# A change to a kernel

A Trainium2 kernel in raw Bass. Each change is traced through the code before it is run; then its result is given, and at the end why.

## The inputs

From the reference program:

~~~python
D_MODEL = 1024
BATCH = 1
SEQ = 512
DEPTH = 1
CHUNK = 64
HEAD_DIM = 64
N_HEADS_FOX = 8
N_HEADS_CHUNK = 8
WIDTH_FOX = N_HEADS_FOX * HEAD_DIM
WIDTH_CHUNK = N_HEADS_CHUNK * HEAD_DIM
LEFT_CHUNKS = 8
BAND_CHUNKS = LEFT_CHUNKS + 1
REL_CLIP = 128
Q_BLOCK = 128
D_FF = 2816
CONV_WIDTH = 3
LN_EPS = 1e-5
N_MOD = 6
PROJ_SIZES = (WIDTH_FOX, WIDTH_FOX, WIDTH_FOX, N_HEADS_FOX,
              WIDTH_CHUNK, WIDTH_CHUNK, WIDTH_CHUNK, D_MODEL, D_MODEL)
PROJ_COLS = sum(PROJ_SIZES)
N_META = 16
EPS = 1e-6
ATT_HEADS = 8
ATT_KV_HEADS = 2
ATT_HEAD_DIM = 64
WINDOW = 128
WINDOW_CHUNKS = WINDOW // CHUNK
GLA_HEADS = 4
GLA_DK = 64
GLA_DV = 128
GLA_GATE_RANK = 16
GLA_GATE_TEMP = 16.0
ATT_Q = ATT_HEADS * ATT_HEAD_DIM
ATT_KV = ATT_KV_HEADS * ATT_HEAD_DIM
GLA_QK = GLA_HEADS * GLA_DK
GLA_V = GLA_HEADS * GLA_DV
SPLITS = (ATT_Q, ATT_KV, ATT_KV, GLA_QK, GLA_QK, GLA_V, GLA_V, GLA_GATE_RANK, D_MODEL, D_MODEL)
_drawn_inputs = setup_inputs
def setup_inputs(seed=0):
    out = dict(first_inputs(seed))
    for name, value in second_inputs(seed + 1).items():
        if name != "x":
            out[name + "_2"] = value
    return out
def setup_inputs(seed=0):
    import zlib
    import numpy as np
    out = dict(_drawn_inputs(seed))
    spreads = {}
    factors = {'rel_bias': 4.532,
     'conv_b': 8.0,
     'b_ada': 5.327,
     'ln1_b': 4.207,
     'ln2_b': 4.463,
     'ffn1_norm_2': 5.965,
     'mix_norm_2': 4.459,
     'gla_gate_b_2': 4.647,
     'gla_out_norm_2': 23.419,
     'att_sinks_2': 64.0,
     'ffn2_norm_2': 21.76}
    for name, (base, spread) in spreads.items():
        noise = np.random.default_rng([zlib.crc32(name.encode()), seed]).standard_normal(out[name].shape)
        drawn = base * np.exp(spread * noise) if base else spread * noise
        out[name] = __import__('jax').numpy.asarray(drawn.astype(out[name].dtype))
    for name, factor in factors.items():
        out[name] = (out[name] * factor).astype(out[name].dtype)
    return out
~~~

## The kernel

This version passes the check below. Parts that the changes do not touch are left out, as marked.

~~~python
from contextlib import ExitStack
import concourse.bass as bass
from concourse import mybir
FP32 = mybir.dt.float32
F32R = mybir.dt.float32r
BF16 = mybir.dt.bfloat16
ACT = mybir.ActivationFunctionType
ALU = mybir.AluOpType
AX = mybir.AxisListType
P = 128
D = 1024
KT = D // P
SEQ = 512
META = 16
TOK = SEQ + META
HALF = TOK // 2
NB = SEQ // P
HEAD = 64
HEADS = 8
CHUNK = 64
D_FF = 2816
FT = D_FF // P
FH = FT // 2
# ... lines 24 to 29 stand in the diff
ADA_LOW = 4
ADA_WOVEN = ADA_FIRST + 2
ADA_BAND = ADA_FIRST + 8
ADA_PAIR = 6
# ... lines 34 to 37 left out
WC = KT * 2 * P
WF = KT // 2 * P
WG = KT * P
WD = FH * P
QSCALE = HEAD ** -0.5
VECS = [("b_ada", ADA), ("conv_w", 3 * 2 * FT), ("conv_b", 2 * FT), ("ln1_g", KT), ("ln1_b", KT),
        ("ln2_g", KT), ("ln2_b", KT), ("ffn1_norm", KT), ("mix_norm", KT), ("ffn2_norm", KT),
        ("final_norm", KT), ("gla_gate_b", 2), ("gla_out_norm", 1), ("sinks", HEADS), ("b_f", 1)]
VEC_AT = {name: sum(w for _, w in VECS[:i]) for i, (name, _) in enumerate(VECS)}
VEC_COLS = sum(w for _, w in VECS)
# ... lines 48 to 52 left out
FRONT = [("Q", 0, 2), ("K", 0, 4), ("V", 0, 0), ("Q", 1, 3), ("K", 1, 5), ("V", 1, 1),
# ... lines 54 to 65 left out
BACK = [("low", 0, 0), ("Q", 0, 72), ("Q", 1, 73), ("KV", 0, 74), ("gq", 0, 75), ("gk", 0, 76), ("gv", 0, 77),
# ... lines 67 to 69 left out
BACK_LEAD = 4
# ... lines 71 to 95 left out
        self.c, self.at, self.words, self.held, self.n = chunk, array_index, words, held, n_batches
def plan():
    stages, c, held, seen = {}, 0, [0, 0], {}
    for name, words, nb in STAGES:
# ... lines 100 to 106 left out
class At:
    def __init__(self, base, step=0, i=0):
        self.base, self.step, self.i = base, step, i
    def __add__(self, k):
        return At(self.base + k, self.step, self.i)
    @property
    def n(self):
        return self.step * self.i + self.base if self.step else self.base
    @property
    def half(self):
        return (self.step // 2) * self.i + self.base // 2 if self.step else self.base // 2
    @property
    def odd(self):
        return self.base % 2
def build_program(nc, wts, wfg, wlow, wdown, wada, cond, vecs, xT, metaT, gate_w, band_rel, cf, cb, cw, cs, out):
    st, words = plan()
    n_chunks = len(words)
    with ExitStack() as ctx:
# ... lines 125 to 127 left out
        def sem(name):
            if name not in sems:
                sems[name] = ctx.enter_context(nc.semaphore(name))
            return sems[name]
        W_raw = sb("W_raw", [P, 2, WC], FP32)
        W_hi = sb("W_hi", [P, 2, WC], F32R)
        with ExitStack() as over:
            W_first = sb("W_first", [P, 2, WC], FP32, over)
        W_lo = sb("W_lo", [P, 2, WC], F32R)
# ... lines 137 to 141 left out
        H_hi = sb("H_hi", [P, KT, TOK], F32R)
        with ExitStack() as over:
            SQ = sb("SQ", [P, KT, TOK], FP32, over)
        H_lo = sb("H_lo", [P, KT, TOK], F32R)
        T = sb("T", [P, 3 * 2 * TOK], FP32)
        V = sb("V", [P, VEC_COLS], FP32)
# ... lines 148 to 153 left out
        one = sb("one", [P, 1], FP32)
        RSC = sb("RSC", [P, NB + 1], FP32)
        stats = sb("stats", [P, 3 * UNITS], FP32)
        stat = stats[:, :].rearrange("p (s t) -> p s t", s=6)
# ... lines 158 to 164 stand in the diff
            G_lo = sb("G_lo", [P, FT, TOK], F32R, over)
        with ExitStack() as over:
            N1 = sb("N1", [P, KT, TOK], FP32, over)
# ... lines 168 to 173 left out
        with ExitStack() as over:
# ... lines 175 to 182 left out
            with ExitStack() as first:
                F = sb("F", [HEADS, 3, SEQ], FP32, first)
# ... lines 185 to 209 left out
        with ExitStack() as over:
# ... lines 211 to 222 left out
            RS = sb("RS", [P, TOK], FP32, over)
# ... lines 224 to 240 left out
        PS = ctx.enter_context(nc.psum_tensor("PS", [P, 8, 512], FP32))
        w_loaded = [sem("w_loaded0"), sem("w_loaded1")]
        w_hi, w_lo = sem("w_hi"), sem("w_lo")
        w_used = sem("w_used")
# ... lines 245 to 252 left out
        def halves(tile, tok):
            return tile.rearrange("p (a t) -> p a t", a=1 if tok == SEQ else 2)
# ... lines 255 to 286 left out
        def back_bank(b, m):
            return 2 * (b % 2) + m
        def back_halves(b):
            return PS[:, back_bank(b, 0):back_bank(b, 0) + 2, 0:HALF]
        def score_bank(t):
            return PS[:, 4 + t % 2, :]
        TURNED, PVOUT = 6, 7
# ... lines 294 to 306 left out
        class Norm:
# ... lines 308 to 310 left out
            def sem(self, what):
                return sem(f"{self.family}_{what}")
# ... lines 313 to 343 left out
            def outs(self, bank):
# ... lines 345 to 362 left out
        LN_IN, LN_1, LN_MID, LN_2, RMS_1, RMS_MIX, RMS_2, RMS_OUT = norms
# ... lines 364 to 379 left out
        def square_tile(k):
            slot = (k - 1) % 3 + 1 if k else 0
# ... lines 382 to 394 left out
        def retire(ins, s, b):
            return ins.then_inc(psum_free[b.odd], 1)
# ... lines 397 to 407 left out
        def walk(eng, split, s, n, per, body, after_first=None, ahead=False):
            end = s.c + n * per
            after = words[end] if end < n_chunks else 0
            def chunks_of_round(i, step, size_after, skip=False):
                for k in range(per):
                    nxt = At(s.c + k + 1, step, i)
                    size = s.words[0] if k < per - 1 else size_after
# ... lines 415 to 436 left out
        def _(sp):
# ... lines 438 to 469 left out
            def load_ada(g):
                t0, t1 = ADA_GROUPS[g]
# ... lines 472 to 496 left out
        def _(pool):
# ... lines 498 to 509 left out
            pool.wait_ge(sem("f_pv"), 2 * HEADS)
            small_load(X[:, :, META:TOK], xT, "x_again")
            small_load(X[:, :, 0:META], metaT, "x_again")
            def low_parts(n, source):
                for k in range(KT):
                    pool.wait_ge(*n.reach("rounded", k + 1))
                    hi = H_hi[:, k, n.at:n.at + n.tok].bitcast(FP32)
                    pool.wait_ge(sem("pair_whole"), k + 1)
                    nc.gpsimd.tensor_tensor(H_lo[:, k, n.at:n.at + n.tok], source(k), hi, ALU.subtract).then_inc(n.sem("done"), 1)
            low_parts(LN_MID, lambda k: N1[:, k, 0:SEQ])
            pool.wait_ge(w_used, st["back"].c)
# ... lines 521 to 526 left out
        def _(pe):
            def mm(*a, **kw):
                return nc.tensor.matmul(*a, **kw)
            def chunk_ready(c):
                pe.wait_ge(w_lo, (c + 1).n)
            def group_free(s, b):
                sm, v = free_at(s, b)
                if not (isinstance(v, int) and v == 0):
                    pe.wait_ge(sm, v)
            def tile_ready(ready, k):
                if ready is not None:
                    pe.wait_ge(*ready(k))
            def normed(n):
# ... lines 540 to 545 stand in the diff
                    a = off + n * stride
                    wh, wl = W_hi[:, slot, a:a + P], W_lo[:, slot, a:a + P]
                    for m, (w, x) in enumerate(((wh, act_hi), (wh, act_lo), (wl, act_hi))):
                        for o, (t0, tn) in outs:
                            last = mm(o, w, x[:, k, t0:t0 + tn], start=start and n == 0 and m == 0,
                                      stop=stop and n == len(ks) - 1 and m == 2)
                return last
            def token_tile(o, tok0, slot, off, stride, n_cols, ready=None):
                for k in range(KT):
                    tile_ready(ready, k)
# ... lines 556 to 564 left out
            def project(s, c, b, tok, at, act_hi=H_hi, act_lo=H_lo, tiles=2, ready=None, within_first=None,
# ... lines 566 to 568 left out
                if ready is not None:
# ... lines 570 to 577 left out
                    last.then_inc(w_used, 1)
# ... lines 579 to 589 left out
                last.then_inc(w_used, 1)
# ... lines 591 to 624 left out
            def front_values(phase):
                n, g, pair, _, i0 = unit(phase * NB)
# ... lines 627 to 708 left out
            def win_scores(t):
# ... lines 710 to 716 left out
                prev, own, _ = win_blocks(i)
# ... lines 718 to 726 left out
            def win_output(phase):
                c = phase % 2 * 2 * P
                outs = [PS[rows_of(half), PVOUT, c:c + 2 * P] for half in range(2)]
# ... lines 730 to 852 left out
            def down_last(s):
                def products(part, half, first, n):
                    ks = range(FH * half + first, FH * half + first + n)
# ... lines 856 to 880 left out
            def win_steps():
                for t in range(WIN_STEPS):
                    v = t - 3
                    if t == 1:
# ... lines 885 to 887 left out
                        for n in range(NB + 1):
                            t0 = META + n * P if n < NB else 0
# ... lines 890 to 903 left out
                            pe.wait_ge(sem("gate_raw"), 2)
# ... lines 905 to 919 left out
            def gla_keys():
# ... lines 921 to 923 left out
                for m in range(2):
                    for n in range(NB + 1):
                        t0 = META + n * P if n < NB else 0
# ... lines 927 to 939 left out
            def gla_scores(m):
# ... lines 941 to 944 left out
                for n in range(NB):
                    for hh in range(2):
                        r, t0 = rows_of(hh), META + n * P
# ... lines 948 to 950 left out
            def gla_out(m):
                bank = 6 - 2 * m
                pe.wait_ge(sem("am_ready"), 2 * m + 2)
                for n in range(NB):
# ... lines 955 to 957 left out
                    for c in (2 * n, 2 * n + 1):
                        for hh in range(2):
                            r, t0 = rows_of(hh), META + c * CHUNK
# ... lines 961 to 987 left out
            def back_tokens(s, k, b, blocks, off, n_cols, out_of):
# ... lines 989 to 991 left out
                for blk in blocks:
                    tok0 = META + blk * P if blk < NB else 0
                    for kt in range(KT):
                        a = kt * 2 * P + off
                        wh, wl = W_hi[:, c.odd, a:a + n_cols], W_lo[:, c.odd, a:a + n_cols]
                        xh, xl = H_hi[:, kt, tok0:tok0 + P], H_lo[:, kt, tok0:tok0 + P]
                        for m, (x, w) in enumerate(((xh, wh), (xh, wl), (xl, wh))):
                            if count % 2 == 0:
                                yield
# ... lines 1001 to 1010 stand in the diff
                        for half in range(2):
# ... lines 1012 to 1018 stand in the diff
                    def of(kt):
                        a = kt * stride + off
# ... lines 1021 to 1029 stand in the diff
                            last.then_inc(sem("back_part"), 1)
                elif what == "KV":
                    last = yield from back_features(s, k, b, weights(0, 2 * P))
                    last.then_inc(sem("back_part"), 1)
                    last = yield from back_features(s, k, b + 1, weights(P, 2 * P))
                elif what == "gv":
                    bank = back_bank(b, 0)
                    last = yield from back_tokens(s, k, b, (NB,), 0, 2 * P, lambda blk: PS[:, bank, 0:2 * P])
                    last.then_inc(sem("back_part"), 1)
                    main = back_bank(b + 1, 0)
                    last = yield from back_tokens(s, k, b + 1, range(NB), 0, 2 * P,
                                                  lambda blk: PS[:, main + blk // 2, blk % 2 * 256:blk % 2 * 256 + 256])
                else:
                    group_free(s, At(b))
                    for m in range(2):
                        for kt in range(KT):
                            wh, wl = weights(m * P, 2 * P)(kt)
                            xh, xl = H_hi[:, kt, META:TOK], H_lo[:, kt, META:TOK]
                            if k == 1 and m == 0 and kt == 5:
                                late_root(RMS_MIX)
                            for n, (w, x) in enumerate(((wh, xh), (wh, xl), (wl, xh))):
                                yield
# ... lines 1052 to 1059 stand in the diff
                        pe.wait_ge(sem("mix_const_loaded"), 48)
                        pe.wait_ge(*RMS_MIX.reach("deviation", 1))
# ... lines 1062 to 1068 stand in the diff
                    for _ in range(WIN_WOVEN[t]):
                        next(dense, None)
                for _ in dense:
                    pass
                dense = (mark for k in range(BACK_FIRST_GLA, len(BACK)) for mark in back_project(s, k))
                for t, _ in enumerate(gla_steps(s)):
                    for _ in range(GLA_WOVEN[t]):
                        next(dense, None)
                for _ in dense:
                    pass
            def merge_one(name, branches, outputs_ready):
                s = st[name]
                with pe.Fori(0, 2) as i:
                    for mp in range(2):
# ... lines 1083 to 1095 left out
                        last.then_inc(w_used, 1)
# ... lines 1097 to 1112 left out
            def down(name, tok, held):
                s = st[name]
                def tiles(i, step, n):
                    for b2 in range(n):
                        b = At(b2, 2 * step, i)
                        for half in range(2):
# ... lines 1119 to 1123 left out
                            ks = range(FH * half, FH * half + FH)
                            feature_tile(outs_of(b, 0, tok, 0), c.odd, 0, P, ks, G_hi, G_lo,
                                         start=half == 0, stop=half == 1).then_inc(w_used, 1)
# ... lines 1127 to 1132 left out
            pe.wait_ge(sem("consts"), 1)
            first_norm()
            first_projections()
            s = st["forget"]
# ... lines 1137 to 1144 stand in the diff
                for _ in front_project(s, k):
                    pass
            pe.wait_ge(sem("const_loaded"), 48)
            dense = (mark for k in range(LEAD, len(FRONT)) for mark in front_project(s, k))
            for t, _ in enumerate(front_steps()):
                for _ in range(WOVEN[t]):
                    next(dense, None)
            for _ in dense:
                pass
            merge_one("merge1", [(O_hi[:, 4 * br:4 * br + 4, :], O_lo[:, 4 * br:4 * br + 4, :]) for br in range(2)],
                      lambda: pe.wait_ge(sem("f_olo"), HEADS))
# ... lines 1156 to 1177 left out
        def _(act):
            def activate(*a, **kw):
                return nc.scalar.activation(*a, **kw)
            def split(c, size, free=False):
                act.wait_ge(w_loaded[c.odd], (c.half + 1) * 16)
                if not free and not (c.step == 0 and c.base < 2):
                    act.wait_ge(w_used, (c + -1).n)
                activate(W_hi[:, c.odd, 0:size], W_raw[:, c.odd, 0:size], ACT.Copy).then_inc(w_hi, 1)
            def used(c):
                act.wait_ge(w_used, (c + 1).n)
            def late_tile(n, k):
# ... lines 1189 to 1191 left out
                activate(H_hi[:, k, n.at:n.at + n.tok], n.src(k), ACT.Copy, scale=n.gain(k)).then_inc(n.sem("rounded"), 1)
# ... lines 1193 to 1237 left out
            def front_steps():
                for t in range(UNITS + 5):
                    u = t - 2
                    if 0 <= u < UNITS:
                        _, _, _, half, i = unit(u)
# ... lines 1243 to 1263 left out
            def front_out(s, k):
                what, g, _ = FRONT[k]
# ... lines 1266 to 1302 left out
            def back_logit():
                act.wait_ge(sem("z_ready"), 1)
                for m in range(2):
                    ins = activate(halves(TA[:, m, :], TOK), PS[:, 4 + 2 * m:6 + 2 * m, 0:HALF], ACT.Identity,
                                   bias=vec("gla_gate_b", m))
                ins.then_inc(sem("gate_raw"), 1)
# ... lines 1309 to 1336 left out
            def win_steps():
                for t in range(WIN_UNITS + 5):
# ... lines 1339 to 1341 left out
                    if 0 <= u < WIN_UNITS:
                        _, _, _, half, i = win_unit(u)
# ... lines 1344 to 1350 left out
                    if t < WIN_UNITS:
                        _, h, _, _, i = win_unit(t)
# ... lines 1353 to 1447 left out
            def up_first(name):
                s = st[name]
                def body(i, step, k):
# ... lines 1451 to 1457 left out
                    for m in range(2):
                        col = i * 2 + (k * FT + m)
                        activate((TA, TB)[k][:, m, 0:SEQ], PS[:, 4 * b.odd + 2 * m, :], ACT.Identity,
                                 bias=vec("conv_b", col), scale=vec("conv_w", col + 2 * 2 * FT)
# ... lines 1462 to 1494 left out
            def first_norm():
# ... lines 1496 to 1503 left out
                for two in range(KT // 2):
# ... lines 1505 to 1507 left out
                    for k in (2 * two, 2 * two + 1):
                        act.wait_ge(*n.reach("rounded", first_step(k, "tile")))
                        activate(H_hi[:, k, META:TOK], N2[:, k, 0:SEQ], ACT.Copy).then_inc(n.sem("rounded"), 1)
            def out_norm():
# ... lines 1512 to 1516 left out
                for part in range(2):
# ... lines 1518 to 1521 left out
                    activate(OUT_DEV[:, two], PS[:, two, 0], ACT.Sqrt, bias=eps_rms[:, :]).then_inc(n.sem("deviation"), 1)
            def pair_norm():
# ... lines 1524 to 1528 left out
                activate(SC[:, C_DEV1, :], SC[:, C_VAR1, :], ACT.Sqrt, bias=eps_ln[:, :]).then_inc(one_.sem("deviation"), 1)
                act.wait_ge(sem("norm_column"), COLUMNS["pair"] + 8)
                activate(SC[:, C_DEV2, :], SC[:, C_VAR2, :], ACT.Sqrt, bias=BS[:, 3:4]).then_inc(one_.sem("deviation"), 1)
                for k in range(KT):
                    act.wait_ge(*one_.reach("scaled", 2 * k + 2))
                    activate(H_hi[:, k, META:TOK], N1[:, k, 0:SEQ], ACT.Identity, bias=two.bias(k)).then_inc(two.sem("rounded"), 1)
                    activate(N1[:, k, 0:SEQ], N1[:, k, 0:SEQ], ACT.Identity, bias=two.bias(k)).then_inc(sem("pair_whole"), 1)
                    activate(one_.src(k), N2[:, k, 0:SEQ], ACT.Identity, bias=one_.bias(k))
            def scale_residual(name, n, per):
                s = st[name]
                def body(i, step, k):
                    if k == 0:
                        if name == "out1":
                            act.wait_ge(sem("x_again"), 32)
                        activate(X[:, bass.ds(i * (KT // n), KT // n), META:TOK], X[:, bass.ds(i * (KT // n), KT // n), META:TOK],
                                 ACT.Copy, scale=ALPHA).then_inc(sem(f"{name}_alpha"), 1)
# ... lines 1545 to 1553 left out
            for at in range(0, P, 32):
                ins = activate(PICK[at:at + HEADS, :], ident[0:HEADS, 0:HEADS], ACT.Copy)
            s = st["first"]
            for k in range(2):
                split(At(k + 2), words[k + 2], free=True)
            for k in range(2):
                front_out(s, k)
            act.wait_ge(w_loaded[0], 48)
# ... lines 1562 to 1569 stand in the diff
            activate(F[:, 1, :], F[:, 1, :], ACT.Ln, bias=one[0:HEADS, :]).then_inc(sem("gate_log"), 1)
            split(At(5), words[5])
            act.wait_ge(sem("fox_scan"), 1)
            for at in (0, HEAD):
                ins = activate(F2[at:at + HEADS, :], F[:, 2, :], ACT.Copy)
# ... lines 1575 to 1598 left out
            for k in range(4):
                split(At(s.c + k + 1), words[s.c + k + 1])
# ... lines 1601 to 1603 left out
                    late_squares(RMS_2, (2 * k, 2 * k + 1))
            up_second("up3", SEQ, RMS_2, (6, 7))
            only_split("down3", 4, 4)
            out_norm()
# ... lines 1608 to 1615 stand in the diff
                dve.wait_ge(w_used, (c + 1).n)
            def late_tile(n, k):
                dve.wait_ge(*n.reach("rounded", k + 1))
                vector.scalar_tensor_tensor(out=H_lo[:, k, n.at:n.at + n.tok], in0=n.src(k), scalar=n.gain(k),
                                            in1=H_hi[:, k, n.at:n.at + n.tok].bitcast(FP32), op0=ALU.mult, op1=ALU.subtract
                                            ).then_inc(n.sem("done"), 1)
            def late_root(n, between=lambda: None):
                for step, (to, by, w) in enumerate(((0, 2, 2), (4, 6, 2), (0, 4, 2), (0, 1, 1))):
# ... lines 1624 to 1630 left out
                vector.reciprocal(RS[:, 0:n.tok], RS[:, 0:n.tok]).then_inc(n.sem("inverse"), 1)
                dve.wait_ge(*n.reach("inverse", 1))
            def add_square(k):
# ... lines 1634 to 1637 left out
                vector.tensor_tensor(square_tile(0), square_tile(0), square_tile(k), ALU.add).then_inc(n.sem("added"), 1)
            def mix_root():
# ... lines 1640 to 1642 left out
                vector.reciprocal(RS[:, :], RS[:, :]).then_inc(n.sem("inverse"), 1)
                dve.wait_ge(*n.reach("inverse", 1))
            def leave(n, k):
                dve.wait_ge(*n.reach("rounded", k + 1))
                hi = H_hi[:, k, n.at:n.at + n.tok].bitcast(FP32)
                lo = H_lo[:, k, n.at:n.at + n.tok]
                if n.bias is None:
                    ins = vector.tensor_tensor(lo, N2[:, k, 0:n.tok], hi, ALU.subtract)
                else:
                    ins = vector.scalar_tensor_tensor(out=lo, in0=N2[:, k, 0:n.tok], scalar=n.bias(k), in1=hi,
                                                      op0=ALU.add, op1=ALU.subtract)
                ins.then_inc(n.sem("done"), 1)
            def norm(n, between=lambda: None, before_scale=lambda: None, after_tile=lambda k: None):
                if n.center:
                    dve.wait_ge(*n.reach("mean", 1))
                    for k in range(KT):
                        vector.tensor_tensor(halves(n.centred(k), n.tok), halves(n.src(k), n.tok), n.spread(4),
                                             ALU.subtract).then_inc(n.sem("centred"), 1)
# ... lines 1661 to 1699 left out
            def front_rest(s, k):
                what, g, _ = FRONT[k]
# ... lines 1702 to 1709 left out
                if what == "Q":
                    ins = vector.scalar_tensor_tensor(out=QL[g][:, :, :], in0=src, scalar=QSCALE,
                                                      in1=QH[g][:, :, :].bitcast(FP32), op0=ALU.mult, op1=ALU.subtract)
                else:
                    ins = vector.tensor_tensor(KR[g][:, :, :], src, KH[g][:, :, :].bitcast(FP32), ALU.subtract)
# ... lines 1715 to 1717 left out
            def band_bias():
# ... lines 1719 to 1721 left out
                vector.tensor_tensor(BAND, BAND, BAND0[:, :].rearrange("p (h o) -> p h o", o=1).to_broadcast([P, HEADS, 2 * P]),
                                     ALU.subtract).then_inc(sem("band_near"), 1)
                dve.wait_ge(sem("band_near"), 2)
                vector.memset(BAND[CHUNK:P, :, P + CHUNK:2 * P], NEG).then_inc(sem("band_bias"), 1)
            def front_dense(s):
                ada = ADA_WOVEN
                for k in range(LEAD, len(FRONT)):
# ... lines 1729 to 1742 left out
                    if k == LEAD + 4:
                        dve.wait_ge(sem("band_hi"), 1)
                        for g in range(2):
                            h = slice(HEADS // 2 * g, HEADS // 2 * (g + 1))
                            vector.tensor_tensor(BAND_lo[g][:, :, :], BAND[:, h, :], BAND_hi[:, h, :].bitcast(FP32), ALU.subtract
                                                 ).then_inc(sem("band_lo"), 1)
                yield STEPS
# ... lines 1750 to 1756 stand in the diff
                b, g = BATCH_OF[k], BACK[k][1]
                bank = back_bank(b, 0)
                vector.tensor_tensor(dst[:, 2 * g:2 * g + 2, :], PS[:, bank:bank + 2, :], root_twice(), ALU.mult).then_inc(sem(done), 1)
# ... lines 1760 to 1762 left out
            def back_query(g):
                dve.wait_ge(sem("att_q_hi"), g + 1)
                vector.scalar_tensor_tensor(out=WQL[:, 2 * g:2 * g + 2, :], in0=GR[:, 2 * g:2 * g + 2, :], scalar=QSCALE,
                                            in1=WQH[:, 2 * g:2 * g + 2, :].bitcast(FP32), op0=ALU.mult, op1=ALU.subtract
                                            ).then_inc(sem("att_q_lo"), 1)
            def back_key(s, k):
                b = BATCH_OF[k]
                dve.wait_ge(sem("back_part"), PART_OF[k])
                vector.tensor_tensor(halves(KT_flat, TOK), back_halves(b), halves(RS[:, :], TOK), ALU.mult).then_inc(sem("att_k_raw"), 1)
                freed(k, "att_k_raw", 1)
            def back_key_low():
                dve.wait_ge(sem("att_k_hi"), 1)
                for at, tok, n in KEY_PIECES:
                    ins = vector.tensor_tensor(KWL[:, at:at + n], KT_flat[:, tok:tok + n], KWH[:, at:at + n].bitcast(FP32), ALU.subtract)
                ins.then_inc(sem("att_k_lo"), 1)
            def back_turned_value(s, k):
                b = BATCH_OF[k]
                used(At(s.c + k))
                vector.tensor_tensor(halves(VT[:, :], TOK), back_halves(b + 1), halves(RS[:, :], TOK), ALU.mult).then_inc(sem("att_v"), 1)
# ... lines 1782 to 1792 left out
            def back_abs():
                dve.wait_ge(sem("gate_raw"), 2)
# ... lines 1795 to 1797 left out
            def back_sums():
                dve.wait_ge(sem("gate_log"), 2)
                dve.wait_ge(sem("gate_min"), 2)
                vector.tensor_tensor(TA[:, :, :], TA[:, :, :], TB[:, :, :], ALU.subtract).then_inc(sem("gate_logsig"), 1)
# ... lines 1802 to 1807 left out
                for m in range(2):
# ... lines 1809 to 1811 left out
                    ins = vector.tensor_tensor(LL[:, m, META:TOK].rearrange("p (n c) -> p n c", c=CHUNK),
# ... lines 1813 to 1815 left out
            def back_decayed(s, k, m):
# ... lines 1817 to 1822 left out
                if BACK[k][0] == "gq":
                    dve.wait_ge(sem("factors"), 3)
                    ins = vector.scalar_tensor_tensor(out=halves(TA[:, m, :], TOK), in0=ps, scalar=HEAD ** -0.5,
                                                      in1=halves(TA[:, m, :], TOK), op0=ALU.mult, op1=ALU.mult)
                else:
                    vector.tensor_tensor(halves(TB[:, m, :], TOK), halves(TB[:, m, :], TOK), ps, ALU.mult)
                    ins = vector.tensor_tensor(halves(LL[:, m, :], TOK), halves(LL[:, m, :], TOK), ps, ALU.mult)
                retire(ins, s, At(b))
            def win_steps():
                for t in range(WIN_UNITS + 6):
# ... lines 1833 to 1838 left out
                    if t < WIN_UNITS:
                        _, h, _, _, i = win_unit(t)
# ... lines 1841 to 1875 left out
            def gla_steps():
                for t in range(GLA_STEPS):
                    if t == 0:
                        vector.memset(AM[:, :, :, :], 0.0).then_inc(sem("am_zero"), 1)
                    if t == 4:
                        dve.wait_ge(sem("kv_ready"), 1)
                        for n in range(GLA_CHUNKS):
                            for m in range(2):
# ... lines 1884 to 1886 left out
                                else:
                                    dve.wait_ge(sem("state_ready"), 2 * (n - 1) + m + 1)
                                    at = META + n * CHUNK - 1
                                    ins = vector.scalar_tensor_tensor(out=S[:, m, n, :], in0=S[:, m, n - 1, :],
# ... lines 1891 to 1933 left out
            def scaled_gate(s, k):
                what, g, _ = BACK[k]
# ... lines 1936 to 1957 left out
            def merge_one(name, m_hi, m_lo):
                s = st[name]
                dve.sem_inc(sem("merged_lo"), 1)
                def body(i, step, k):
# ... lines 1962 to 1964 left out
                    if part == 0:
                        if name == "merge2":
                            used(c)
                            for m in range(2):
                                ins = vector.tensor_tensor(TB[:, m, 0:SEQ], PS[:, 4 * b.odd + 2 * m, :], RS[:, META:TOK], ALU.mult)
# ... lines 1970 to 1976 left out
                    for m in range(2):
                        for br in range(2):
                            tile = (TA, TB)[br][:, m, 0:SEQ]
                            ins = vector.tensor_tensor(tile, tile, PS[:, 4 * b.odd + 2 * m + br, :], ALU.mult)
# ... lines 1981 to 1990 left out
            def residual_sum(name, tiles_per_batch, gain, tok, at):
                s = st[name]
                n, per = (2, 2) if tiles_per_batch == 2 else (4, 4)
                def body(i, step, k):
# ... lines 1995 to 2003 left out
                    for m in range(tiles_per_batch):
# ... lines 2005 to 2007 left out
                        if gain is None:
                            ins = vector.tensor_tensor(halves(x, tok), ps, halves(x, tok), ALU.add)
                        else:
                            g = 0.5 if gain == 0.5 else mod1[:, bass.ds(f + MODCOL[gain], 1)]
                            ins = vector.scalar_tensor_tensor(out=halves(x, tok), in0=ps, scalar=g, in1=halves(x, tok),
# ... lines 2013 to 2180 left out
            def up_first(name):
                s = st[name]
                dve.sem_inc(sem("hidden_prod"), 1)
                def body(i, step, k):
                    b = At(k, step, i)
                    tile = (TA, TB)[k]
                    for tap in (1, 2):
                        for m in range(2):
# ... lines 2189 to 2193 left out
                            ins = vector.scalar_tensor_tensor(
# ... lines 2195 to 2210 left out
            def up_second(name, tok, n):
                s = st[name]
                def body(i, step, k):
                    b = At(k, step, i)
                    used(At(s.c + k, step, i))
                    for m in range(2):
                        ins = vector.tensor_tensor(halves((TA, TB)[k][:, m, 0:tok], tok), pview(b, m, tok),
# ... lines 2218 to 2240 left out
            def first_modulation(g):
# ... lines 2242 to 2246 left out
                vector.tensor_scalar(first_mod(mod1, 1, g), first_mod(mod, 1, g), 1.0, None, ALU.add).then_inc(sem("mod_first"), 1)
                dve.wait_ge(sem("mod_first"), g + 1)
            def first_norm():
                n = LN_IN
                dve.sem_inc(w_lo, 2)
                for j in range(KT // 2):
                    dve.wait_ge(sem(f"x_loaded{j}"), 16)
                    vector.tensor_tensor(N2[:, j, 0:SEQ], n.src(2 * j), n.src(2 * j + 1), ALU.add).then_inc(sem("presummed"), 1)
                dve.wait_ge(*n.reach("mean", 1))
                for k in range(KT):
                    vector.tensor_tensor(n.src(k), n.src(k), PS[:, 4, :], ALU.subtract).then_inc(n.sem("centred"), 1)
# ... lines 2258 to 2275 left out
                for k in range(KT):
                    dve.wait_ge(*n.reach("rounded", first_step(k, "hi")))
                    vector.tensor_tensor(H_lo[:, k, META:TOK], N2[:, k, 0:SEQ], H_hi[:, k, META:TOK].bitcast(FP32), ALU.subtract
                                         ).then_inc(n.sem("done"), 1)
            def modulation(c0, c1, done):
# ... lines 2281 to 2284 left out
                vector.tensor_scalar(mod1[:, c0:c1], mod[:, c0:c1], 1.0, None, ALU.add).then_inc(sem(done), 1)
# ... lines 2286 to 2289 left out
            vector.memset(F2[:, :].bitcast(FP32), 0.0).then_inc(sem("consts"), 1)
            vector.memset(PICK[:, :].bitcast(FP32), 0.0).then_inc(sem("consts"), 1)
            first_norm()
# ... lines 2293 to 2299 stand in the diff
            dve.wait_ge(sem("v_part"), 1)
            vector.tensor_tensor(W_lo[:, 0, WF:WC], W_raw[:, 0, WF:WC], W_hi[:, 0, WF:WC].bitcast(FP32), ALU.subtract)
# ... lines 2302 to 2307 stand in the diff
            take_ada(ADA_FIRST + 1, ADA_WOVEN)
            dve.wait_ge(sem("gate_log"), 1)
            dve.wait_ge(sem("gate_min"), 1)
            vector.tensor_tensor(F[:, 0, :], F[:, 0, :], F[:, 1, :], ALU.subtract).then_inc(sem("gate_logsig"), 1)
            dve.wait_ge(sem("gate_logsig"), 1)
            vector.tensor_tensor_scan(F[:, 2, :], one[0:HEADS, :].to_broadcast([HEADS, SEQ]), F[:, 0, :], 0.0,
                                      ALU.mult, ALU.subtract).then_inc(sem("fox_scan"), 1)
# ... lines 2315 to 2348 left out
            for k in range(4):
                split(At(s.c + k + 1), words[s.c + k + 1])
                used(At(s.c + k))
                for t in (2 * k, 2 * k + 1):
                    x = X[:, t, META:TOK]
                    vector.tensor_tensor(x, PS[:, 4 * (k % 2) + 2 * (t % 2), :], x, ALU.add).then_inc(sem("residual"), 1)
# ... lines 2355 to 2360 left out
def kernel(**inputs):
# ... lines 2362 to 2373 left out
    def features(x):
        return x.T.reshape(KT, P, -1).transpose(1, 0, 2)
# ... lines 2376 to 2383 left out
    (aq, ak, av, gq, gk, gv, gr, low, ga2, gb2) = np.split(w2, np.cumsum([512, 128, 128, 256, 256, 512, 512, RANK, D]), axis=1)
# ... lines 2385 to 2416 left out
    parts = {
# ... lines 2418 to 2422 left out
        "sinks": np.broadcast_to(a["att_sinks_2"][0], (P, HEADS)),
        "b_f": np.concatenate([a["b_f"][0], np.zeros(P - HEADS, f32)])[:, None],
    }
    rel = a["rel_bias"][0][:, 1:][:, ::-1]
    band_rel = np.concatenate([np.repeat(rel[:, :1], P - 1, axis=1), rel, rel[:, -1:]], axis=1)
    arrays = {
        "wts": np.stack(wts), "wfg": forget, "wlow": lowrank,
        "wdown": np.concatenate([down_chunks(a["w_down"][0]), down_chunks(a["ffn1_w_down_2"][0]),
# ... lines 2431 to 2437 stand in the diff
    nc = bacc.Bacc("TRN2", target_bir_lowering=False, num_devices=1)
    aps = {k: nc.dram_tensor(f"in_{k}", v.shape, mybir.dt.from_np(v.dtype), kind="ExternalInput").ap()
           for k, v in arrays.items()}
    out = nc.dram_tensor("out", (P, KT, SEQ), FP32, kind="ExternalOutput").ap()
# ... lines 2442 to 2444 left out
    return np.ascontiguousarray(y.transpose(2, 1, 0).reshape(1, SEQ, D))
~~~

## The check

Each version is built for the chip and then run in the instruction-level simulator with its race detector on. The run must end, and the outputs must be finite and agree with the reference within bounds. A version can fail by a data race, a semaphore race, a deadlock, NaN or inf, wrong values, a read of memory that it has not written, or a refusal by the build. The simulator fills memory that was never written with NaN and refuses most reads of bytes that still belong to an earlier tile.

## Change 1, to the kernel above

~~~diff
--- before.py
+++ after.py
@@ -24,6 +24,7 @@
 GLA_HEADS = 4
 GLA_CHUNKS = SEQ // CHUNK
 RANK = 16
+FORGET_AT, LOW_AT = 32, RANK
 ADA = 6 * KT
 ADA_FIRST = 2 * KT
 ADA_GROUPS = ((0, 2), (8, 10), (2, 4), (10, 12), (4, 6), (12, 14), (6, 8), (14, 16))
@@ -158,7 +159,7 @@
         fstat = stats[:, :].rearrange("p (s t) -> p s t", s=3)
         BAND = T[:, 0:2 * D].rearrange("p (h c) -> p h c", h=HEADS)
         TA, TB, TC = (T[:, n * 2 * TOK:(n + 1) * 2 * TOK].rearrange("p (m t) -> p m t", m=2) for n in range(3))
-        GW = TC[0:RANK, 1, 0:2 * P]
+        GW = TC[0:2 * RANK, 1, 0:2 * P]
         ident, exch, tri = CF[:, 0:P], CF[:, P:2 * P], CF[:, 2 * P:3 * P]
         with ExitStack() as over:
             G_hi = sb("G_hi", [P, FT, TOK], F32R, over)
@@ -540,6 +541,14 @@
                 return lambda k: n.reach("done", k + 1)
             def merged(name):
                 return lambda k: (sem("merged_lo"), MERGED[name] + k // 2 + 2 + (name == "merge2"))
+            def narrow_tile(outs, slot, ks, start, stop):
+                for n, k in enumerate(ks):
+                    w = W_hi[:, slot, n * P:(n + 1) * P]
+                    for m, x in enumerate((H_hi, H_lo)):
+                        for o, (t0, tn) in outs:
+                            last = mm(o, w, x[:, k, t0:t0 + tn], start=start and n == 0 and m == 0,
+                                      stop=stop and n == len(ks) - 1 and m == 1)
+                return last
             def feature_tile(outs, slot, off, stride, ks, act_hi, act_lo, start=True, stop=True, ready=None):
                 for n, k in enumerate(ks):
                     tile_ready(ready, k)
@@ -1001,10 +1010,21 @@
                             count += 1
                             last = mm(out_of(blk), x, w, start=kt == 0 and m == 0, stop=kt == KT - 1 and m == 2)
                 return last
-            def back_features(s, k, b, w_of, ready=None):
+            def back_low(s, ready):
+                c = At(s.c)
+                chunk_ready(c)
+                group_free(s, At(0))
+                for kt in range(KT):
+                    tile_ready(ready, kt)
+                    w = W_hi[:, c.odd, kt * P:(kt + 1) * P]
+                    for n, x in enumerate((H_hi, H_lo)):
+                        for half in range(2):
+                            last = mm(PS[:, back_bank(0, half), 0:HALF], w, x[:, kt, half * HALF:(half + 1) * HALF],
+                                      start=kt == 0 and n == 0, stop=kt == KT - 1 and n == 1)
+                last.then_inc(w_used, 1)
+            def back_features(s, k, b, w_of):
                 group_free(s, At(b))
                 for kt in range(KT):
-                    tile_ready(ready, kt)
                     wh, wl = w_of(kt)
                     for n, (w, x) in enumerate(((wh, H_hi), (wh, H_lo), (wl, H_hi))):
                         yield
@@ -1012,7 +1032,7 @@
                             last = mm(PS[:, back_bank(b, half), 0:HALF], w, x[:, kt, half * HALF:(half + 1) * HALF],
                                       start=kt == 0 and n == 0, stop=kt == KT - 1 and n == 2)
                 return last
-            def back_project(s, k, ready=None):
+            def back_project(s, k):
                 what, g, _ = BACK[k]
                 c, b = At(s.c + k), BATCH_OF[k]
                 def weights(off, stride):
@@ -1021,9 +1041,7 @@
                         return W_hi[:, c.odd, a:a + P], W_lo[:, c.odd, a:a + P]
                     return of
                 chunk_ready(c)
-                if what == "low":
-                    last = yield from back_features(s, k, b, weights(0, P), ready)
-                elif what in ("gq", "gk"):
+                if what in ("gq", "gk"):
                     for m in range(2):
                         last = yield from back_features(s, k, b + m, weights(m * P, 2 * P))
                         if m == 0:
@@ -1052,8 +1070,9 @@
                                 last = mm(PS[:, back_bank(b, m), :], w, x, start=kt == 0 and n == 0, stop=kt == KT - 1 and n == 2)
                 last.then_inc(w_used, 1)
             def back(s):
-                for k in range(BACK_LEAD):
-                    for _ in back_project(s, k, normed(RMS_MIX) if k == 0 else None):
+                back_low(s, normed(RMS_MIX))
+                for k in range(1, BACK_LEAD):
+                    for _ in back_project(s, k):
                         pass
                     if k == 1:
                         pe.wait_ge(*free_at(s, At(2)))
@@ -1062,7 +1081,7 @@
                         for m in range(2):
                             for half in range(2):
                                 last = mm(PS[:, 4 + 2 * m + half, 0:HALF], GW[:, m * P:(m + 1) * P],
-                                          TC[0:RANK, 0, half * HALF:(half + 1) * HALF], start=True, stop=True)
+                                          TC[0:2 * RANK, 0, half * HALF:(half + 1) * HALF], start=True, stop=True)
                         last.then_inc(sem("z_ready"), 1)
                 dense = (mark for k in range(BACK_LEAD, BACK_FIRST_GLA) for mark in back_project(s, k))
                 for t, _ in enumerate(win_steps()):
@@ -1137,8 +1156,7 @@
             for half in range(2):
                 c = At(s.c + half)
                 chunk_ready(c)
-                last = feature_tile([(score_bank(1), (META, SEQ))], c.odd, 0, P, range(4 * half, 4 * half + 4),
-                                    H_hi, H_lo, start=half == 0, stop=half == 1)
+                last = narrow_tile([(score_bank(1), (META, SEQ))], c.odd, range(4 * half, 4 * half + 4), half == 0, half == 1)
                 last.then_inc(w_used, 1)
             s = st["first"]
             for k in range(2, LEAD):
@@ -1562,8 +1580,7 @@
             activate(W_hi[:, 0, WF:WC], W_raw[:, 0, WF:WC], ACT.Copy).then_inc(sem("v_part"), 1)
             split(At(4), WF)
             used(At(3))
-            activate(F[:, 0, :], score_bank(1)[0:HEADS, :], ACT.Identity, bias=V[0:HEADS, VEC_AT["b_f"]:VEC_AT["b_f"] + 1]
-                     ).then_inc(sem("gate_raw"), 1)
+            activate(F[:, 1, :], score_bank(1)[FORGET_AT:FORGET_AT + HEADS, :], ACT.Copy).then_inc(sem("gate_raw"), 1)
             act.wait_ge(sem("gate_abs"), 1)
             activate(F[:, 1, :], F[:, 1, :], ACT.Exp, scale=-1.0).then_inc(sem("gate_exp"), 1)
             act.wait_ge(sem("gate_exp"), 1)
@@ -1608,8 +1625,16 @@
         @block.vector
         def _(dve):
             vector = nc.vector
-            def split(c, size):
+            def split(c, size, narrow=None):
                 dve.wait_ge(w_hi, (c + 1).n)
+                if narrow is None and size == WG:
+                    narrow = RANK, LOW_AT
+                if narrow is not None:
+                    n, at = narrow
+                    raw, hi = (w[:, c.odd, 0:size].rearrange("p (k n) -> p k n", n=P) for w in (W_raw, W_hi))
+                    vector.tensor_tensor(hi[:, :, at:at + n], raw[:, :, 0:n], hi[:, :, 0:n].bitcast(FP32), ALU.subtract
+                                         ).then_inc(w_lo, 1)
+                    return
                 vector.tensor_tensor(W_lo[:, c.odd, 0:size], W_raw[:, c.odd, 0:size],
                                      W_hi[:, c.odd, 0:size].bitcast(FP32), ALU.subtract).then_inc(w_lo, 1)
             def used(c):
@@ -1750,7 +1775,7 @@
                 front_rest(s, len(FRONT) - 1)
             def back_low(s):
                 used(At(s.c))
-                retire(vector.tensor_tensor(halves(TC[0:RANK, 0, :], TOK), PS[0:RANK, 0:2, 0:HALF], halves(RS[0:RANK, :], TOK), ALU.mult),
+                retire(vector.tensor_tensor(halves(TC[0:2 * RANK, 0, :], TOK), PS[0:2 * RANK, 0:2, 0:HALF], halves(RS[0:2 * RANK, :], TOK), ALU.mult),
                        s, At(0))
             def scaled_pair(s, k, dst, done):
                 used(At(s.c + k))
@@ -2293,7 +2318,7 @@
             s = st["first"]
             dve.wait_ge(sem("first_quarter"), 1)
             for k in range(2):
-                split(At(k + 2), words[k + 2])
+                split(At(k + 2), words[k + 2], (HEADS, FORGET_AT))
             for k in range(2):
                 front_rest(s, k)
             dve.wait_ge(w_used, 1)
@@ -2302,6 +2327,9 @@
             split(At(4), WF)
             take_ada(ADA_FIRST, ADA_FIRST + 1)
             dve.wait_ge(sem("gate_raw"), 1)
+            vector.scalar_tensor_tensor(out=F[:, 0, :], in0=score_bank(1)[0:HEADS, :], scalar=V[0:HEADS, VEC_AT["b_f"]:VEC_AT["b_f"] + 1],
+                                        in1=F[:, 1, :], op0=ALU.add, op1=ALU.add).then_inc(sem("gate_sum"), 1)
+            dve.wait_ge(sem("gate_sum"), 1)
             vector.scalar_tensor_tensor(out=F[:, 1, :], in0=F[:, 0, :], scalar=-1.0, in1=F[:, 0, :], op0=ALU.mult,
                                         op1=ALU.max).then_inc(sem("gate_abs"), 1)
             vector.tensor_scalar(F[:, 0, :], F[:, 0, :], 0.0, None, ALU.min).then_inc(sem("gate_min"), 1)
@@ -2431,7 +2459,7 @@
                                  down_chunks(a["ffn2_w_down_2"][0])]),
         "wada": a["w_ada"][0].T.reshape(ADA, P, D), "cond": np.broadcast_to(a["c"][0], (P, D)),
         "vecs": np.concatenate([parts[n] for n, _ in VECS], axis=1),
-        "xT": features(a["x"][0]), "metaT": features(a["meta_tokens_2"]), "gate_w": a["gla_gate_w_2"][0],
+        "xT": features(a["x"][0]), "metaT": features(a["meta_tokens_2"]), "gate_w": np.concatenate([a["gla_gate_w_2"][0]] * 2),
         "band_rel": band_rel, "cf": cf, "cb": cb, "cw": cw, "cs": reset,
     }
     arrays = {k: np.ascontiguousarray(v) for k, v in arrays.items()}
~~~

### Trace

**Step 1. The hunks in order.**
- Constants: `FORGET_AT, LOW_AT = 32, RANK`, that is 32 and 16.
- `GW` grows from 16 to 32 partitions of `TC[.., 1, 0:256]`.
- PE: new `narrow_tile`, with two products per k from `W_hi` only. New `back_low` into banks 0 and 1. `back_features` and `back_project` lose `ready` and the "low" arm.
- PE `back`: low is called first, then k = 1..3. The gate matmul contracts over 32 partitions.
- PE forget: `narrow_tile` into `score_bank(1)`, bank 5.
- ACT: partitions 32..39 of bank 5 are copied to `F[:, 1, :]`, incrementing `gate_raw`.
- DVE `split`: a narrow form writes the low parts into `W_hi`, incrementing `w_lo`.
- DVE `back_low`: 32 partitions. DVE forget: a new sum with the new semaphore `gate_sum`.
- Host: `gate_w` is stacked twice, giving shape (32, 256).

**Step 2. Are the chunks that take the narrow form the forget chunks?** DVE calls `split(At(k + 2), words[k + 2], (HEADS, FORGET_AT))` for chunks 2 and 3. ACT executes `used(At(3))`, a wait for `w_used >= 4`, directly before it reads bank 5, so chunk 3 is the last forget chunk. PE takes k-tiles 0..3 for half 0 and 4..7 for half 1, four tiles of 128 columns, which is WF = 512. The view `(k n)` with n = 128 gives k = 4. Chunk 4 is `split(At(4), WF)`: its size 512 differs from WG = 1024 and narrow is None, so it keeps the wide form.

**Step 3. Which chunks meet `size == WG`?** WC = 2048, WF = 512, WD = 11*128 = 1408, WG = 1024. The printed code reads Q, KV, gq, gk and gv at stride 2P (WC), and the down chunks at stride P over 11 tiles (WD). Only low has eight tiles at stride P. The STAGES table is left out, so a further WG stage cannot be excluded from the print, but no printed consumer has that shape.

**Step 4. Is the write into `W_hi` ordered?** For chunk 2, DVE waits `w_hi >= 3`, met by ACT's copy of columns 0:512 of slot 0. It reads columns 0:8 of each tile and writes columns 32:40, which are disjoint. PE waits `w_lo >= 3`, because `chunk_ready` uses (c + 1).n. The two initial increments are `dve.sem_inc(w_lo, 2)`, so the third is the narrow one. ACT's next write of slot 0, columns 0:512, is `split(At(4), WF)`, which waits `w_used >= 3`. PE gives that only after it used chunk 2, hence after the DVE write. The separate copy of `W_hi[:, 0, WF:WC]` touches columns 512 and up, outside the forget chunk. Chunk 3 works in slot 1 the same way, with `w_hi >= 4`. The low chunk sits between the usual `w_hi` and `w_used` waits.

**Step 5. `W_lo` shares space with `W_first`. Did the old narrow writes protect anything?** They only wrote. The next write of `W_lo[:, 0, 0:512]` is chunk 4's, after `w_hi >= 5`, which follows ACT's wait for `w_used >= 3`, so chunk 0's readers are done. The write of `W_lo[:, 0, WF:WC]` keeps its own `w_used >= 1`. No reader of forget or low data in `W_lo` remains: `narrow_tile` and `back_low` name only `W_hi`.

**Step 6. The forget sum by hand.** At k = 0, m = 0, half 0, the start flag is set. It stays clear for k = 1 and through half 1, and stop falls at n = 3, m = 1 of half 1. Rows 0..7 get hi weights times (H_hi + H_lo). Rows 32..39 get lo weights times the same. Other rows are unused. ACT copies rows 32..39 to `F[:, 1, :]`; input start 32 with output start 0 mirrors the printed copy from `ident[0:HEADS]` to `PICK[at:at + HEADS]` at multiples of 32. DVE adds `psum + b_f + F1` into `F[:, 0, :]`. The full product results, with the lo*lo term as an extra.

**Step 7. Are DVE's accesses there ordered?** `gate_raw >= 1` follows ACT's read, which followed `w_used >= 4`, so PE has finished and ACT has left bank 5. The next DVE instruction reads `F[:, 0, :]` and overwrites `F[:, 1, :]`. The Trainium skill's VectorE page says that DRAIN does not make a same-engine read-after-write safe; `dve.wait_ge(sem("gate_sum"), 1)` stands between. The bias in `V` was formerly read by ACT at the same point. Any load wait ACT had for it precedes `gate_raw` in its order, and the diff removes none. Operands: one PSUM input, one SBUF tensor and one `[8, 1]` scalar, all legal.

**Step 8. Can PE overwrite bank 5 while DVE still reads it?** This is a new reader after `gate_raw`, so a PE wait on `gate_raw >= 1` alone would no longer suffice. PE's front score waits are left out. In the print, the path from this sum runs `gate_sum`, `gate_logsig`, `fox_scan`, then ACT's copy into `F2`. If PE's first forget-attention scores consume `F2`, they are later than the DVE read. The only printed PE wait on `gate_raw` is for 2, in the later block. The question stays open to that extent, with no printed line showing a conflict. Whether `front_project` for k = 2 onward touches bank 5 is also left out.

**Step 9. Low by hand.** DVE writes `hi[:, :, 16:32] = raw[:, :, 0:16] - hi[:, :, 0:16]` for eight tiles. `back_low` waits `tile_ready` per kt and starts banks 0 and 1 each at kt = 0, n = 0. It stops at kt = 7, n = 1 and increments `w_used` once, as the removed path did. Both uses of H are covered, since `done` for a tile follows its `rounded`. `k == 1` still occurs in `range(1, BACK_LEAD)`, so the `free_at` wait survives, as does the single `retire`. `late_root(RMS_MIX)` is in the Q arm at k = 1 and stays.

**Step 10. The gate matmul.** `TC[0:32, 0, :]` gets rows 0..15 hi and 16..31 lo, all written by DVE. `GW` rows 0..31 hold the gate weights twice, so the contraction yields gate times (hi + lo). The DMA's source and destination both have 32 partitions. Its line is left out, but the increment is per DMA and the wait for 48 holds. Rows 16..31 of `TC` have no separate printed user. `RS[0:32]` lies inside the 128-row tile.

**Step 11. Weighing.** Counts, flags and values agree, and the host array matches the wider view. The riskiest access is DVE's new read of bank 5. Its start is closed by `dve.wait_ge(sem("gate_raw"), 1)`, while its end rests on PE's scores following the `fox_scan` chain. The DVE write into `W_hi` is closed by `dve.wait_ge(w_hi, (c + 1).n)`. The forecast is a pass, with a bank 5 race as the residual risk.

Verdict before the run: it passes the check (chance of passing: 85 in 100).

### Result

The version passed the check.

## Why change 1 passed

A near version read memory that it had not written, or went out of bounds:

~~~text
RuntimeError: Attempt to read data for sbuf tensor W_lo (id: 9) accessed memory that's potentially conflicting with
  - W_first (line 127, 
~~~

From that version to this one:

~~~diff
--- before.py
+++ after.py
@@ -25,5 +25,5 @@
 GLA_CHUNKS = SEQ // CHUNK
 RANK = 16
-NARROW = {KT // 2 * P: (HEADS, 32), KT * P: (RANK, RANK)}
+FORGET_AT, LOW_AT = 32, RANK
 ADA = 6 * KT
 ADA_FIRST = 2 * KT
@@ -1581,5 +1581,5 @@
             split(At(4), WF)
             used(At(3))
-            activate(F[:, 1, :], score_bank(1)[32:32 + HEADS, :], ACT.Copy).then_inc(sem("gate_raw"), 1)
+            activate(F[:, 1, :], score_bank(1)[FORGET_AT:FORGET_AT + HEADS, :], ACT.Copy).then_inc(sem("gate_raw"), 1)
             act.wait_ge(sem("gate_abs"), 1)
             activate(F[:, 1, :], F[:, 1, :], ACT.Exp, scale=-1.0).then_inc(sem("gate_exp"), 1)
@@ -1626,8 +1626,10 @@
         def _(dve):
             vector = nc.vector
-            def split(c, size):
+            def split(c, size, narrow=None):
                 dve.wait_ge(w_hi, (c + 1).n)
-                if size in NARROW:
-                    n, at = NARROW[size]
+                if narrow is None and size == WG:
+                    narrow = RANK, LOW_AT
+                if narrow is not None:
+                    n, at = narrow
                     raw, hi = (w[:, c.odd, 0:size].rearrange("p (k n) -> p k n", n=P) for w in (W_raw, W_hi))
                     vector.tensor_tensor(hi[:, :, at:at + n], raw[:, :, 0:n], hi[:, :, 0:n].bitcast(FP32), ALU.subtract
@@ -2317,5 +2319,5 @@
             dve.wait_ge(sem("first_quarter"), 1)
             for k in range(2):
-                split(At(k + 2), words[k + 2])
+                split(At(k + 2), words[k + 2], (HEADS, FORGET_AT))
             for k in range(2):
                 front_rest(s, k)
~~~

The easiest break is in choosing which chunks take the narrow split, which fills spare columns of `W_hi` and leaves `W_lo` unwritten. Chunks 2 and 3 hold the forget weights, 512 columns each. Chunk 4's first part is also WF = KT // 2 * P = 512 columns, yet it is an ordinary weight chunk whose consumer needs `W_lo`.

Here the forget calls pass `(HEADS, FORGET_AT)` explicitly. `split(At(4), WF)` passes nothing, and 512 is not WG = 1024, so it writes `W_lo[:, 0, 0:512]`. Only size WG turns narrow by itself, and the low chunk is the printed stage with that shape.

The near version chose by `if size in NARROW`, with a key `KT // 2 * P`. Chunk 4 matched, so the low parts of only the first 8 columns of each tile were formed, they overwrote columns 32:40 of that `W_hi` tile, and `W_lo[:, 0, 0:512]` stayed unwritten. `w_lo` was still incremented, which let the PE's `chunk_ready` pass. The message names a read of `W_lo` conflicting with `W_first`, whose bytes it overlays; the reader is likely a front projection on chunk 4, since the message is cut before naming the instruction. The rule comes from the message and the check: for most reads, the bytes must have been last written under their own tensor.

The new accesses also keep the order: the narrow write waits on `w_hi`, and the new sum waits on `gate_raw`. Chip behaviour: not run.

The trace in hindsight. The forecast was right. Step 2 decided it: it noted that chunk 4 has size 512, differs from WG and has narrow None, so it keeps the wide form. Step 5 adds that chunk 4 writes `W_lo[:, 0, 0:512]` and that no narrow chunk's low parts are read from there. Step 8 left open whether a later PE write reaches bank 5 while DVE reads it; the pass reports no such conflict in the simulator. Steps 3, 8 and 10 rested partly on left-out lines: the stage table, the PE score waits, and the gate weight load.

To carry over. When a size-dependent shortcut in a shared split helper skips writing one buffer, list every call that can meet its condition, including partial chunks of equal size, and check that each such chunk's consumer no longer reads that buffer.
